# A change to a kernel

A Trainium2 kernel in Tile. Each change is traced through the code before it is run; then its result is given, and at the end why.

## The inputs

From the reference program:

~~~python
D_MODEL = 1024
BATCH = 1
SEQ = 256
DEPTH = 1
RET_HEADS = 8
RET_DK = 64
RET_DV = 128
RET_CHUNK = 128
DIFF_HEADS = 8
DIFF_DK = 64
DIFF_DV = 2 * DIFF_DK
Q_BLOCK = 128
EPS = 1e-6
RET_QK = RET_HEADS * RET_DK
RET_V = RET_HEADS * RET_DV
DIFF_QK = DIFF_HEADS * 2 * DIFF_DK
DIFF_V = DIFF_HEADS * DIFF_DV
IN_SPLITS = (RET_QK, RET_QK, RET_V, RET_V, DIFF_QK, DIFF_QK, DIFF_V, DIFF_V, D_MODEL, D_MODEL)
N_IN = 2 * RET_QK + 2 * RET_V + 2 * DIFF_QK + 2 * DIFF_V + 2 * D_MODEL
DEPTH_2 = 2
N_A = DEPTH_2 // 2
N_B = DEPTH_2 - N_A
N_HEADS = 16
HEAD_DIM = D_MODEL // N_HEADS
D_FF = 2816
CONV_WIDTH = 31
RMS_EPS = 1e-6
LN_EPS = 1e-5
HALF_STEP = 0.5
_drawn_inputs = setup_inputs
def setup_inputs(seed=0):
    out = dict(first_inputs(seed))
    for name, value in second_inputs(seed + 1).items():
        if name != "x":
            out[name + "_2"] = value
    return out
def setup_inputs(seed=0):
    import zlib
    import numpy as np
    out = dict(_drawn_inputs(seed))
    spreads = {}
    factors = {'ret_norm_g': 8.0,
     'diff_q_norm_g': 8.0,
     'diff_k_norm_g': 8.0,
     'diff_lq1': 200.0,
     'diff_lk1': 46.352,
     'diff_lq2': 8.0,
     'diff_lk2': 8.0,
     'diff_sub_norm_g': 8.0,
     'ffn1_norm_2': 5.305,
     'mix_norm_2': 4.666,
     'ffn2_norm_2': 6.256,
     'conv_b_pw1_2': 32.222,
     'conv_b_dw_2': 22.959,
     'conv_ln_g_2': 19.764,
     'conv_ln_b_2': 39.9,
     'conv_b_pw2_2': 28.198,
     'kv_norm_2': 18.5,
     'final_norm_2': 25.778}
    for name, (base, spread) in spreads.items():
        noise = np.random.default_rng([zlib.crc32(name.encode()), seed]).standard_normal(out[name].shape)
        drawn = base * np.exp(spread * noise) if base else spread * noise
        out[name] = __import__('jax').numpy.asarray(drawn.astype(out[name].dtype))
    for name, factor in factors.items():
        out[name] = (out[name] * factor).astype(out[name].dtype)
    return out
~~~

## The kernel

This version passes the check below. Parts that the changes do not touch are left out, as marked.

~~~python
from contextlib import ExitStack
import numpy as np
import concourse.bass as bass
import concourse.tile as tile
from concourse import mybir
F32 = mybir.dt.float32
F32R = mybir.dt.float32r
AF = mybir.ActivationFunctionType
ALU = mybir.AluOpType
AX = mybir.AxisListType
P = 128
S = 256
D = 1024
KD = D // P
DFF = 2816
KF = DFF // P
FSPLIT = (0, 8, 15, 22)
TAPS = 31
PAD = TAPS - 1
EPS = 1e-6
LN_EPS = 1e-5
NEG = -1.0e30
LAM_INIT = 0.2
SLOT = KD * P
_PCOLS = [
# ... lines 26 to 29 left out
PCOL = {}
NPC = 0
for _n, _w in _PCOLS:
    PCOL[_n] = NPC
    NPC += _w
_CCOLS = [("ident", 128), ("dist", 384), ("tri", 128), ("smask", 384), ("decay", 8 * 256)]
CCOL = {}
NCC = 0
# ... lines 38 to 40 left out
class Weights:
    def __init__(self, nc, raw, hi, lo, order, ahead_dma, ahead_split):
        self.nc, self.raw, self.hi, self.lo = nc, raw, hi, lo
        self.order = order
        self.ad, self.asp = ahead_dma, ahead_split
        self.raws, self.pairs = [], []
        self.pos = 0
    def _dma(self, i):
        ap = self.order[i]
        n = ap.shape[1] * ap.shape[2]
        t = self.raw.tile([P, SLOT], F32, tag="wraw", name=f"wraw{i}")
        self.nc.sync.dma_start(out=t[:, :n], in_=ap.rearrange("p a b -> p (a b)"))
        self.raws.append(t)
    def _split(self, i):
        ap = self.order[i]
        n = ap.shape[1] * ap.shape[2]
        r = self.raws[i]
        h = self.hi.tile([P, SLOT], F32R, tag="whi", name=f"whi{i}")
        l = self.lo.tile([P, SLOT], F32R, tag="wlo", name=f"wlo{i}")
        self.nc.scalar.activation(h[:, :n], r[:, :n], AF.Copy)
        self.nc.vector.tensor_tensor(l[:, :n], r[:, :n], h.bitcast(F32)[:, :n], op=ALU.subtract)
        self.raws[i] = None
        sh = dict(a=ap.shape[1])
        self.pairs.append((
            h[:, :n].rearrange("p (a b) -> p a b", **sh), l[:, :n].rearrange("p (a b) -> p a b", **sh)
        ))
    def fill(self):
        last = len(self.order)
        while len(self.pairs) < min(self.pos + self.asp, last):
            while len(self.raws) < min(len(self.pairs) + self.ad, last):
                self._dma(len(self.raws))
            self._split(len(self.pairs))
        while len(self.raws) < min(len(self.pairs) + self.ad, last):
            self._dma(len(self.raws))
    def next(self):
        self.fill()
        w = self.pairs[self.pos]
        self.pairs[self.pos] = None
        self.pos += 1
        return w
class Rows:
    def __init__(self, gens=()):
        self.q = list(gens)
    def add(self, g):
        self.q.append(g)
    def tick(self):
        for g in list(self.q):
            try:
                next(g)
            except StopIteration:
                self.q.remove(g)
    def drain(self):
        while self.q:
            self.tick()
def block_kernel(tc, A, out, taps=None):
    nc = tc.nc
    taps = taps or {}
    es = ExitStack()
    with es:
        body(es, tc, nc, A, out, taps)
def body(es, tc, nc, A, out, taps):
    PSUM = bass.MemoryType.PSUM
    const = es.enter_context(tc.tile_pool(name="const", bufs=1))
    rawp = es.enter_context(tc.tile_pool(name="rawp", bufs=5))
    hip = es.enter_context(tc.tile_pool(name="hip", bufs=5))
    lop = es.enter_context(tc.tile_pool(name="lop", bufs=5))
    xp = es.enter_context(tc.tile_pool(name="xp", bufs=1))
    small = es.enter_context(tc.tile_pool(name="small", bufs=2))
    plin = es.enter_context(tc.tile_pool(name="plin", bufs=3, space=PSUM))
    psc = es.enter_context(tc.tile_pool(name="psc", bufs=2, space=PSUM))
    pat = es.enter_context(tc.tile_pool(name="pat", bufs=2, space=PSUM))
    psm = es.enter_context(tc.tile_pool(name="psm", bufs=1, space=PSUM))
    es.enter_context(tc.manual_schedule())
    def tap(name, t, shape):
        if name in taps:
            nc.sync.dma_start(out=taps[name], in_=t)
    w_in = A["w_in"]
    order = []
# ... lines 119 to 131 left out
    def ffn_order(nm, l):
        o = []
        for f in range(KF):
            o += [A[nm + "g"][l, f], A[nm + "u"][l, f]]
        for n in range(KD):
            o += [A[nm + "d"][l, n][:, a:b, :] for a, b in zip(FSPLIT, FSPLIT[1:])]
        return o
    order += ffn_order("f1", 0)
    for c in range(KD):
# ... lines 141 to 146 left out
    order += [A["w_v"][c] for c in range(4)]
    order += [A["w_q"][c] for c in range(4, 8)]
    order += [A["w_v"][c] for c in range(4, 8)]
    order += [A["w_ao"][c] for c in range(KD)]
    order += ffn_order("f2", 1)
    W = Weights(nc, rawp, hip, lop, order, 5, 4)
    h = [xp.tile([P, S], F32, name=f"h{k}") for k in range(KD)]
    prm = const.tile([P, NPC], F32, name="prm")
    W._dma(0)
    nc.scalar.dma_start(out=prm, in_=A["params"])
    for k in range(KD):
        (nc.scalar if k % 2 else nc.gpsimd).dma_start(out=h[k], in_=A["x"][:, k, :])
    cst = const.tile([P, 1024], F32, name="cst")
    nc.gpsimd.dma_start(out=cst, in_=A["consts"][:, 0:1024])
    def pc(name, j=0):
        c = PCOL[name] + j
        return prm[:, c:c + 1]
    def cc(name):
        o, n = CCOL[name]
        return cst[:, o:o + n]
    ident = cc("ident")
    ones = const.tile([P, P], F32, name="ones")
    nc.vector.memset(ones, 1.0)
    epst = const.tile([P, 2], F32, name="epst")
    nc.vector.memset(epst[:, 0:1], EPS)
    nc.vector.memset(epst[:, 1:2], LN_EPS)
    half = const.tile([P, 2], F32, name="half")
    nc.vector.memset(half, 0.0)
    nc.vector.memset(half[0:64, 0:1], 1.0)
    nc.vector.memset(half[64:128, 1:2], 1.0)
    ident_r = const.tile([P, P], F32R, name="ident_r")
    nc.scalar.activation(ident_r, ident, AF.Copy)
    def mm(o, l, r, start, stop, **kw):
        nc.tensor.matmul(o, l, r, start=start, stop=stop, **kw)
    def mm3(o, wh, wl, xh, xl, start, stop, **kw):
        mm(o, wh, xh, start, False, **kw)
        mm(o, wh, xl, False, False, **kw)
        mm(o, wl, xh, False, stop, **kw)
    def split(dst_hi, dst_lo, src):
        nc.scalar.activation(dst_hi, src, AF.Copy)
        nc.vector.tensor_tensor(dst_lo, src, dst_hi.bitcast(F32), op=ALU.subtract)
    xpool = {"x": xp}
    def newx(tag):
        xp = xpool[tag]
        return (
            [xp.tile([P, S], F32R, tag=f"{tag}h{k}", name=f"{tag}h{k}") for k in range(KD)],
            [xp.tile([P, S], F32R, tag=f"{tag}l{k}", name=f"{tag}l{k}") for k in range(KD)],
        )
    class Norm:
        def __init__(self, targets, stats=True):
            self.targets = targets
            self.x = [newx(t) for t, _, _ in targets]
            self.stats = stats
            self.acc = None
        def chunk(self, k):
            for (tag, gn, gj), (xh, xl) in zip(self.targets, self.x):
                g = pc(gn, gj + k)
                nc.scalar.activation(xh[k], h[k], AF.Copy, scale=g)
                nc.vector.scalar_tensor_tensor(
                    out=xl[k], in0=h[k], scalar=g, in1=xh[k].bitcast(F32),
                    op0=ALU.mult, op1=ALU.subtract)
            if not self.stats:
                return
            if k == 0:
                self.acc = small.tile([P, S], F32, tag="nacc", name="nacc")
                nc.gpsimd.tensor_tensor(self.acc, h[k], h[k], op=ALU.mult)
            elif k < KD - 1:
                sq = small.tile([P, S], F32, tag="nsq", name="nsq")
                nc.gpsimd.tensor_tensor(sq, h[k], h[k], op=ALU.mult)
                nc.gpsimd.tensor_tensor(self.acc, self.acc, sq, op=ALU.add)
            else:
                self.sq = small.tile([P, S], F32, tag="nsq7", name="nsq7")
                nc.scalar.activation(self.sq, h[k], AF.Square)
        def finish(self):
            ss = psm.tile([P, 512], F32, tag="sm", name="ss")
            for t in range(2):
                for j, src in enumerate((self.acc, self.sq)):
                    mm(ss[:, t:t + 1], src[:, t * P:(t + 1) * P], ones[:, 0:1], j == 0, j == 1)
            r = small.tile([P, 2], F32, tag="rtok", name="rtok")
            nc.scalar.activation(r, ss[:, 0:2], AF.Sqrt, scale=1.0 / D, bias=epst[:, 0:1])
            self.rtok = small.tile([P, 2], F32, tag="rtok2", name="rtok2")
            nc.vector.reciprocal(self.rtok, r)
            rb = psm.tile([P, 512], F32, tag="sm", name="rb")
            for t in range(2):
                mm(rb[:, t * P:(t + 1) * P], self.rtok[:, t:t + 1].to_broadcast([P, P]), ident, True, True)
            self.R = small.tile([P, S], F32, tag="R", name="R")
            nc.scalar.activation(self.R, rb[:, 0:S], AF.Copy)
            self.R2 = self.R[:, None, :].to_broadcast([P, 2, S])
    bg = Rows()
    def lin1(ps, xh, xl, kn=KD):
        wh, wl = W.next()
        for k in range(kn):
            mm3(ps, wh[:, k, :], wl[:, k, :], xh[k], xl[k], k == 0, k == kn - 1)
        bg.tick()
    def lin2(ps, xh, xl, late=False, mid=None):
        if late:
            ws = [W.next(), W.next()]
            for c in range(2):
                wh, wl = ws[c]
                for k in range(KD - 1):
                    mm3(ps[:, c * S:(c + 1) * S], wh[:, k, :], wl[:, k, :], xh[k], xl[k],
                        c == 0 and k == 0, False)
            if mid is not None:
                mid()
            k = KD - 1
            for c in range(2):
                wh, wl = ws[c]
                mm3(ps[:, c * S:(c + 1) * S], wh[:, k, :], wl[:, k, :], xh[k], xl[k], False, c == 1)
            bg.tick()
            bg.tick()
        else:
            for c in range(2):
                wh, wl = W.next()
                for k in range(KD):
                    mm3(ps[:, c * S:(c + 1) * S], wh[:, k, :], wl[:, k, :], xh[k], xl[k],
                        c == 0 and k == 0, c == 1 and k == KD - 1)
                bg.tick()
    def lint():
        return plin.tile([P, 512], F32, tag="lin", name="lin")
    def two(ps):
        return ps.rearrange("p (a b) -> p a b", a=2)
    def linv(xh, xl, half_i, dst, rtok, tiles):
        ps = [lint(), lint()]
        for kq in range(tiles):
            wh, wl = W.next()
            for j in range(2):
                k = kq * 2 + j
                for t in range(2):
                    ts = slice(t * P, (t + 1) * P)
                    mm3(ps[t], xh[k][:, ts], xl[k][:, ts], wh[:, j, :], wl[:, j, :],
                        k == 0, k == KD - 1)
            bg.tick()
        for t in range(2):
            nc.scalar.activation(dst[:, t, half_i * 512:(half_i + 1) * 512], ps[t], AF.Copy,
                                 scale=rtok[:, t:t + 1])
    def rsqrt_rows(ss_ps, G, scale, pool):
        r = pool.tile([P, 2 * G], F32, tag="rr", name="rr")
        nc.scalar.activation(r, ss_ps[:, 0:2 * G], AF.Sqrt, scale=scale, bias=epst[:, 0:1])
        r2 = pool.tile([P, 2 * G], F32, tag="rr2", name="rr2")
        nc.vector.reciprocal(r2, r)
        tp = psm.tile([P, 512], F32, tag="sm", name="tp")
        for t in range(2):
            nc.tensor.transpose(tp[0:G, t * P:(t + 1) * P], r2[:, t * G:(t + 1) * G], ident)
        rh = pool.tile([G, S], F32R, tag=f"rh{G}", name="rh")
        rl = pool.tile([G, S], F32R, tag=f"rl{G}", name="rl")
        nc.scalar.activation(rh, tp[0:G, 0:S], AF.Copy)
        nc.vector.tensor_tensor(rl, tp[0:G, 0:S], rh.bitcast(F32), op=ALU.subtract)
        return rh, rl
    b1 = ExitStack()
    s8 = b1.enter_context(tc.tile_pool(name="s8", bufs=8))
    at1 = b1.enter_context(tc.tile_pool(name="at1", bufs=1))
    at2 = b1.enter_context(tc.tile_pool(name="at2", bufs=2))
    def big(name, dt=F32):
        return s8.tile([P, KD, S], dt, tag="s8", name=name)
    decay = at1.tile([P, 8, 256], F32, name="decay")
    nc.gpsimd.dma_start(out=decay, in_=A["consts"][:, 1024:].rearrange("p (a b) -> p a b", a=8))
    dist_r = at1.tile([P, 384], F32R, name="dist_r")
    nc.scalar.activation(dist_r, cc("dist"), AF.Copy)
    idh = at1.tile([P, 8, P], F32R, name="idh")
    for hd in range(8):
        nc.scalar.activation(idh[:, hd, :], ident, AF.Copy, scale=2.0 ** -(hd + 1))
    sel32 = s8.tile([32, 32, 64], F32R, tag="s8", name="sel32")
    nc.scalar.activation(sel32, ident[0:32, 0:32][:, :, None].to_broadcast([32, 32, 64]), AF.Copy)
    lam = at1.tile([P, 4], F32, name="lam")
    prod = at1.tile([P, 2], F32, name="prod")
    nc.vector.tensor_tensor(prod[:, 0:1], pc("lq1"), pc("lk1"), op=ALU.mult)
    nc.vector.tensor_tensor(prod[:, 1:2], pc("lq2"), pc("lk2"), op=ALU.mult)
    lps = psm.tile([P, 512], F32, tag="sm", name="lps")
    mm(lps[:, 0:2], ones, prod, True, True)
    nc.scalar.activation(lam[:, 0:2], lps[:, 0:2], AF.Exp)
    nc.vector.tensor_tensor(lam[:, 2:3], lam[:, 1:2], lam[:, 0:1], op=ALU.subtract)
    nc.vector.tensor_scalar(lam[:, 3:4], lam[:, 2:3], LAM_INIT, None, op0=ALU.subtract)
    qg = at1.tile([P, 1], F32, name="qg")
    nc.vector.tensor_scalar(qg, pc("q_g"), 0.125, None, op0=ALU.mult)
    subg = at1.tile([P, 8], F32, name="subg")
    sg0 = PCOL["sub_g"]
    nc.vector.tensor_scalar(subg, prm[:, sg0:sg0 + 8], 1.0 - LAM_INIT, None, op0=ALU.mult)
    n0 = Norm([("x", "norm_g", 0)])
    for k in range(KD):
        n0.chunk(k)
    xh, xl = n0.x[0]
    qd, kd = big("qd"), big("kd")
    ssd = pat.tile([P, 512], F32, tag="at", name="ssd")
    first = True
    for side, dst in enumerate((qd, kd)):
        for c in range(0, 8, 2):
            ps = lint()
            if first:
                lin2(ps, xh, xl, late=True, mid=n0.finish)
                first = False
            else:
                lin2(ps, xh, xl)
            nc.vector.tensor_tensor(dst[:, c:c + 2, :], two(ps), n0.R2, op=ALU.mult)
            for j in range(2):
                sq = at2.tile([P, S], F32, tag="sq", name="sq")
                nc.gpsimd.tensor_tensor(sq, dst[:, c + j, :], dst[:, c + j, :], op=ALU.mult)
                def stat(sq=sq, g=side * 16 + 2 * (c + j)):
                    yield
                    yield
                    for t in range(2):
                        mm(ssd[:, t * 32 + g:t * 32 + g + 2], sq[:, t * P:(t + 1) * P], half, True, True)
                bg.add(stat())
    vd = big("vd").rearrange("p (t a) s -> p t (a s)", t=2)
    od = big("od")
    ctx = {}
    def qk_norm():
        yield
        yield
        yield
        ctx["rows"] = rsqrt_rows(ssd, 32, 1.0 / 64, at1)
        yield
    def dhead(hd):
        rh, rl = ctx["rows"]
        bc = pat.tile([P, 512], F32, tag="at", name="bc")
        for side in range(2):
            g0 = side * 16 + 2 * hd
            sel = sel32[:, g0:g0 + 2, :].rearrange("p a b -> p (a b)")
            for j, m in enumerate((rh, rl)):
                mm(bc[:, side * S:(side + 1) * S], sel, m, side == 0 and j == 0, side == 1 and j == 1)
        for side, (dst, g) in enumerate(((qd, qg[:, 0:1]), (kd, pc("k_g")))):
            nc.vector.scalar_tensor_tensor(
                out=dst[:, hd, :], in0=dst[:, hd, :], scalar=g, in1=bc[:, side * S:(side + 1) * S],
                op0=ALU.mult, op1=ALU.mult)
        yield
        sc = [psc.tile([P, 512], F32, tag="sc", name="sc") for _ in range(2)]
        for j in range(2):
            pr = slice(64 * j, 64 * j + 64)
            mm(sc[j][:, 0:384], idh[:, hd, :], dist_r, True, False)
            mm(sc[j][:, 0:256], qd[pr, hd, P:S], kd[pr, hd, :], False, False)
            mm(sc[j][:, 256:384], qd[pr, hd, 0:P], kd[pr, hd, 0:P], False, True)
        yield
        pt = at2.tile([P, 2, 384], F32, tag="pt", name="pt")
        st = at2.tile([P, 16], F32, tag="st", name="st")
        for j in range(2):
            for t in range(2):
                cs = slice(0, 256) if t == 0 else slice(256, 384)
                i = 2 * j + t
                nc.vector.tensor_reduce(st[:, i:i + 1], sc[j][:, cs], axis=AX.X, op=ALU.max, negate=True)
                nc.scalar.activation(pt[:, j, cs], sc[j][:, cs], AF.Exp, bias=st[:, i:i + 1],
                                     accum_out=st[:, 4 + i:5 + i])
        yield
        nc.vector.reciprocal(st[:, 8:12], st[:, 4:8])
        nc.vector.tensor_scalar(st[:, 12:14], st[:, 10:12], lam[:, 3:4], None, op0=ALU.mult)
        at = at2.tile([P, 384], F32, tag="a", name="a")
        for t in range(2):
            cs = slice(0, 256) if t == 0 else slice(256, 384)
            nc.vector.tensor_scalar(at[:, cs], pt[:, 0, cs], st[:, 8 + t:9 + t], None, op0=ALU.mult)
            nc.vector.scalar_tensor_tensor(
                out=at[:, cs], in0=pt[:, 1, cs], scalar=st[:, 12 + t:13 + t], in1=at[:, cs],
                op0=ALU.mult, op1=ALU.add)
        yield
        tp = pat.tile([P, 512], F32, tag="at", name="tp")
        nc.tensor.transpose(tp[:, 0:128], at[:, 256:384], ident)
        nc.tensor.transpose(tp[:, 128:256], at[:, 0:128], ident)
        nc.tensor.transpose(tp[:, 256:384], at[:, 128:256], ident)
        aT = at2.tile([P, 384], F32, tag="aT", name="aT")
        nc.scalar.activation(aT, tp[:, 0:384], AF.Copy)
        yield
        pv = pat.tile([P, 512], F32, tag="at", name="pv")
        es_ = slice(hd * P, (hd + 1) * P)
        mm(pv[:, 0:256], vd[:, 0, es_], aT[:, 0:256], True, False)
        mm(pv[:, 128:256], vd[:, 1, es_], aT[:, 256:384], False, True)
        nc.scalar.activation(od[:, hd, :], pv[:, 0:256], AF.Copy)
        yield
    def dgroup():
        yield from qk_norm()
        for hd in range(8):
            live.append(dhead(hd))
            yield
            yield
        ctx["d_started"] = True
    live = []
    def run_live():
        while True:
            for g in list(live):
                try:
                    next(g)
                except StopIteration:
                    live.remove(g)
            if not live and ctx.get("d_started"):
                return
            yield
    bg.add(run_live())
    bg.add(dgroup())
    for hf in range(2):
        linv(xh, xl, hf, vd, n0.rtok, 4)
    qr, kr = at1.tile([P, 4, S], F32, name="qr"), at1.tile([P, 4, S], F32, name="kr")
    for dst in (qr, kr):
        for c in range(0, 4, 2):
            ps = lint()
            lin2(ps, xh, xl)
            nc.vector.tensor_tensor(dst[:, c:c + 2, :], two(ps), n0.R2, op=ALU.mult)
    vr = big("vr").rearrange("p (t a) s -> p t (a s)", t=2)
    for hf in range(2):
        linv(xh, xl, hf, vr, n0.rtok, 4)
    bg.drain()
    orr = big("orr")
    def rhead(hd):
        pr = slice(64 * (hd % 2), 64 * (hd % 2) + 64)
        c = hd // 2
        sc = psc.tile([P, 512], F32, tag="sc", name="sc")
        mm(sc[:, 0:256], kr[pr, c, 0:P], qr[pr, c, :], True, False)
        mm(sc[:, 256:384], kr[pr, c, P:S], qr[pr, c, P:S], False, True)
        yield
        wt = at2.tile([P, 384], F32, tag="a", name="wt")
        nc.vector.tensor_tensor(wt[:, 0:256], sc[:, 0:256], decay[:, hd, :], op=ALU.mult)
        nc.vector.tensor_tensor(wt[:, 256:384], sc[:, 256:384], decay[:, hd, 0:P], op=ALU.mult)
        yield
        pv = pat.tile([P, 512], F32, tag="at", name="pv")
        es_ = slice(hd * P, (hd + 1) * P)
        mm(pv[:, 0:256], vr[:, 0, es_], wt[:, 0:256], True, False)
        mm(pv[:, 128:256], vr[:, 1, es_], wt[:, 256:384], False, True)
        nc.scalar.activation(orr[:, hd, :], pv[:, 0:256], AF.Copy)
        yield
    def head_stats(src, ss):
        for hd in range(8):
            sq = at2.tile([P, S], F32, tag="sq", name="sq")
            nc.gpsimd.tensor_tensor(sq, src[:, hd, :], src[:, hd, :], op=ALU.mult)
            yield
            for t in range(2):
                mm(ss[:, t * 8 + hd:t * 8 + hd + 1], sq[:, t * P:(t + 1) * P], ones[:, 0:1], True, True)
    def gated(src, gate, gcol, rows, dh, dl):
        rh, rl = rows
        for hd in range(8):
            bc = pat.tile([P, 512], F32, tag="at", name="bc")
            sel = ident_r[0:8, hd:hd + 1].to_broadcast([8, P])
            mm(bc[:, 0:S], sel, rh, True, False)
            mm(bc[:, 0:S], sel, rl, False, True)
            nc.vector.scalar_tensor_tensor(out=src[:, hd, :], in0=src[:, hd, :], scalar=gcol(hd), in1=bc[:, 0:S],
                                           op0=ALU.mult, op1=ALU.mult)
            nc.gpsimd.tensor_tensor(src[:, hd, :], src[:, hd, :], gate[:, hd, :], op=ALU.mult)
            yield
            split(dh[:, hd, :], dl[:, hd, :], src[:, hd, :])
    def gates(dst, func):
        for c in range(0, 8, 2):
            ps = lint()
            lin2(ps, xh, xl)
            t = at2.tile([P, 2, S], F32, tag="pt", name="gt")
            nc.vector.tensor_tensor(t, two(ps), n0.R2, op=ALU.mult)
            nc.scalar.activation(dst[:, c:c + 2, :], t, func)
    gd = big("gd")
    ssd2 = pat.tile([P, 512], F32, tag="at", name="ssd2")
    def d_stats():
        yield from head_stats(od, ssd2)
        yield
        ctx["drows"] = rsqrt_rows(ssd2, 8, 1.0 / 128, at1)
    def r_all():
        for hd in range(8):
            yield from rhead(hd)
    bg.add(d_stats())
    gates(gd, AF.Silu)
    bg.drain()
    odh, odl = big("odh", F32R), big("odl", F32R)
    bg.add(gated(od, gd, lambda hd: subg[:, hd:hd + 1], ctx["drows"], odh, odl))
    bg.add(r_all())
    gr = big("gr")
    gates(gr, AF.Silu)
    mgr = big("mgr")
    gates(mgr, AF.Sigmoid)
    bg.drain()
    ssr = pat.tile([P, 512], F32, tag="at", name="ssr")
    def r_stats():
        yield from head_stats(orr, ssr)
        yield
        ctx["rrows"] = rsqrt_rows(ssr, 8, 1.0 / 128, at1)
    bg.add(r_stats())
    mgd = big("mgd")
    gates(mgd, AF.Sigmoid)
    bg.drain()
    orh, orl = big("orh", F32R), big("orl", F32R)
    bg.add(gated(orr, gr, lambda hd: pc("ret_g", hd), ctx["rrows"], orh, orl))
    m = mgd
    odhs, odls = [odh[:, k, :] for k in range(8)], [odl[:, k, :] for k in range(8)]
    for c in range(0, 8, 2):
        ps = lint()
        lin2(ps, odhs, odls)
        nc.vector.tensor_tensor(m[:, c:c + 2, :], two(ps), mgd[:, c:c + 2, :], op=ALU.mult)
    bg.drain()
    orhs, orls = [orh[:, k, :] for k in range(8)], [orl[:, k, :] for k in range(8)]
    mh, ml = big("mh", F32R), big("ml", F32R)
    for c in range(0, 8, 2):
        ps = lint()
        lin2(ps, orhs, orls)
        t = at2.tile([P, 2, S], F32, tag="pt", name="gt")
        nc.vector.tensor_tensor(t, two(ps), mgr[:, c:c + 2, :], op=ALU.mult)
        nc.vector.tensor_tensor(t, t, m[:, c:c + 2, :], op=ALU.add)
        split(mh[:, c:c + 2, :], ml[:, c:c + 2, :], t)
    mhs, mls = [mh[:, k, :] for k in range(8)], [ml[:, k, :] for k in range(8)]
    n1 = Norm([("x", "f1n", 0)])
    for c in range(0, 8, 2):
        ps = lint()
        lin2(ps, mhs, mls, late=(c == 0))
        for j in range(2):
            nc.vector.tensor_tensor(h[c + j], ps[:, j * S:(j + 1) * S], h[c + j], op=ALU.add)
            n1.chunk(c + j)
    for k in range(KD):
        tap(f"b1_{k}", h[k], None)
    b1.close()
    def ffn(norm, nxt):
        xh, xl = norm.x[0]
        with tc.tile_pool(name="mid", bufs=1) as midp, tc.tile_pool(name="ftmp", bufs=3) as ft:
            mh, ml = [], []
            for f in range(KF):
                ps = lint()
                lin2(ps, xh, xl, late=(f == 0), mid=norm.finish if f == 0 and norm.stats else None)
                t = ft.tile([P, 2, S], F32, tag="t", name="t")
                nc.vector.tensor_tensor(t, two(ps), norm.R2, op=ALU.mult)
                sg = ft.tile([P, S], F32, tag="sg", name="sg")
                nc.scalar.activation(sg, t[:, 0, :], AF.Silu)
                mf = ft.tile([P, S], F32, tag="mf", name="mf")
                nc.vector.tensor_tensor(mf, sg, t[:, 1, :], op=ALU.mult)
                a = midp.tile([P, S], F32R, name=f"mh{f}")
                b = midp.tile([P, S], F32R, name=f"ml{f}")
                split(a, b, mf)
                mh.append(a)
                ml.append(b)
            for n in range(KD):
                ps = lint()
                for f0, f1 in zip(FSPLIT, FSPLIT[1:]):
                    wh, wl = W.next()
                    for f in range(f0, f1):
                        k = f - f0
                        mm3(ps[:, 0:S], wh[:, k, :], wl[:, k, :], mh[f], ml[f], f == 0, f == KF - 1)
                nc.vector.scalar_tensor_tensor(out=h[n], in0=ps[:, 0:S], scalar=0.5, in1=h[n],
                                               op0=ALU.mult, op1=ALU.add)
                nxt(n)
    def conv(norm, nxt):
        xh, xl = norm.x[0]
        with tc.tile_pool(name="cv", bufs=1) as cv, tc.tile_pool(name="ct", bufs=3) as ct:
            glu = [cv.tile([P, PAD + S], F32, name=f"glu{c}") for c in range(KD)]
            y = [cv.tile([P, S], F32, name=f"y{c}") for c in range(KD)]
# ... lines 578 to 580 left out
            def tap_w(c, j):
                o = w0 + c * TAPS + j
                return prm[:, o:o + 1]
            mean = psc.tile([P, 512], F32, tag="sc", name="mean")
            om = cv.tile([P, P], F32, name="om")
            nc.vector.memset(om, 1.0 / D)
            def conv_chunk(c):
                nc.vector.tensor_scalar(y[c], glu[c][:, 0:S], tap_w(c, 0), pc("b_dw", c),
                                        op0=ALU.mult, op1=ALU.add)
                for j in range(1, TAPS):
                    nc.vector.scalar_tensor_tensor(out=y[c], in0=glu[c][:, j:j + S], scalar=tap_w(c, j), in1=y[c],
                                                   op0=ALU.mult, op1=ALU.add)
                    if j % 4 == 3:
                        yield
                mm(mean[:, 0:S], om, y[c], c == 0, c == KD - 1)
            def conv_all():
                for c in range(KD):
                    while c >= ctx["glu"]:
                        yield
                    yield from conv_chunk(c)
            ctx["glu"] = 0
            bg.add(conv_all())
            for c in range(KD):
                ps = lint()
                lin2(ps, xh, xl, late=(c == 0), mid=norm.finish if c == 0 else None)
                t = ct.tile([P, 2, S], F32, tag="t", name="t")
                nc.vector.tensor_tensor(t, two(ps), norm.R2, op=ALU.mult)
                sg = ct.tile([P, S], F32, tag="sg", name="sg")
# ... lines 609 to 613 left out
            mn = ct.tile([P, S], F32, tag="mn", name="mn")
            nc.scalar.activation(mn, mean[:, 0:S], AF.Copy)
            var = psc.tile([P, 512], F32, tag="sc", name="var")
            for c in range(KD):
                nc.vector.tensor_tensor(y[c], y[c], mn, op=ALU.subtract)
                sq = ct.tile([P, S], F32, tag="sq", name="sq")
                nc.scalar.activation(sq, y[c], AF.Square)
                for t in range(2):
                    mm(var[:, t:t + 1], sq[:, t * P:(t + 1) * P], ones[:, 0:1],
                       c == 0 and t == 0, c == KD - 1 and t == 1)
            r = ct.tile([P, 4], F32, tag="lr", name="lr")
            nc.scalar.activation(r[:, 0:2], var[:, 0:2], AF.Sqrt, scale=1.0 / D, bias=epst[:, 1:2])
            nc.vector.reciprocal(r[:, 2:4], r[:, 0:2])
            rb = psm.tile([P, 512], F32, tag="sm", name="rb")
            for t in range(2):
                mm(rb[:, t * P:(t + 1) * P], r[:, 2 + t:3 + t].to_broadcast([P, P]), ident, True, True)
            zh, zl = newx("x")
            for c in range(KD):
                nc.vector.tensor_tensor(y[c], y[c], rb[:, 0:S], op=ALU.mult)
                z = ct.tile([P, S], F32, tag="z", name="z")
                nc.scalar.activation(z, y[c], AF.Silu, scale=pc("ln_g", c), bias=pc("ln_b", c))
                split(zh[c], zl[c], z)
            for c in range(0, KD, 2):
                ps = lint()
                lin2(ps, zh, zl, late=(c == 0))
                for j in range(2):
                    n = c + j
                    nc.vector.scalar_tensor_tensor(out=h[n], in0=ps[:, j * S:(j + 1) * S], scalar=pc("b_pw2", n),
                                                   in1=h[n], op0=ALU.add, op1=ALU.add)
                    nxt(n)
    xpool["y"] = es.enter_context(tc.tile_pool(name="yp", bufs=1))
    n2 = Norm([("x", "mixn", 0)])
    ffn(n1, n2.chunk)
    for k in range(KD):
        tap(f"f1_{k}", h[k], None)
    n3 = Norm([("y", "f2n", 0)])
    conv(n2, n3.chunk)
    for k in range(KD):
        tap(f"cv_{k}", h[k], None)
    n4 = Norm([("x", "f1n", 8), ("y", "kvn", 0)])
    ffn(n3, n4.chunk)
    for k in range(KD):
        tap(f"f2_{k}", h[k], None)
    kvp = es.enter_context(tc.tile_pool(name="kvp", bufs=1))
    kt = kvp.tile([P, KD, S], F32, name="kt")
    kvh, kvl = n4.x[1]
    for c in range(0, KD, 2):
        ps = lint()
        lin2(ps, kvh, kvl, late=(c == 0), mid=n4.finish if c == 0 else None)
        nc.vector.tensor_tensor(kt[:, c:c + 2, :], two(ps), n4.R2, op=ALU.mult)
    kv_rtok = kvp.tile([P, 2], F32, name="kv_rtok")
    nc.vector.tensor_copy(kv_rtok, n4.rtok)
    n4.stats = False
    n5 = Norm([("x", "mixn", 8)])
    ffn(n4, n5.chunk)
    for k in range(KD):
        tap(f"l1f1_{k}", h[k], None)
    with tc.tile_pool(name="sa", bufs=1) as sa, tc.tile_pool(name="sb", bufs=2) as sb:
        qt = sa.tile([P, KD, S], F32, name="qt")
        vt = sa.tile([P, 2, D], F32, name="vt")
        ntri = sa.tile([P, P], F32, name="ntri")
        nc.vector.tensor_scalar(ntri, cc("tri"), -1.0, None, op0=ALU.mult)
        nones = sa.tile([P, P], F32, name="nones")
        nc.vector.memset(nones, -1.0)
        smask = sa.tile([P, 384], F32R, name="smask")
        nc.scalar.activation(smask, cc("smask"), AF.Copy)
        xpool["o"] = sa
        oh, ol = newx("o")
        wts = {}
        def shead(hd):
            pr = slice(64 * (hd % 2), 64 * (hd % 2) + 64)
            c = hd // 2
            z = psc.tile([P, 512], F32, tag="sc", name="z")
            mm(z[:, 0:384], ident_r, smask, True, False)
            mm(z[:, 0:256], kt[pr, c, 0:P], qt[pr, c, :], False, False)
            mm(z[:, 256:384], kt[pr, c, P:S], qt[pr, c, P:S], False, True)
            yield
            e = sb.tile([P, 384], F32, tag="e", name="e")
            nc.scalar.activation(e, z[:, 0:384], AF.Abs)
            nc.scalar.activation(e, e, AF.Exp, scale=-1.0)
            nc.scalar.activation(e, e, AF.Ln, bias=1.0)
            sp = sb.tile([P, 384], F32, tag="sp", name="sp")
            nc.vector.scalar_tensor_tensor(out=sp, in0=z[:, 0:384], scalar=0.0, in1=e, op0=ALU.max, op1=ALU.add)
            yield
            kw = dict(skip_group_check=True)
            mm(z[:, 0:256], ntri, sp[:, 0:256], False, False, **kw)
            mm(z[:, 128:256], nones, sp[:, 256:384], False, False, **kw)
            mm(z[:, 256:384], ntri, sp[:, 256:384], False, True, **kw)
            yield
            wt = sa.tile([P, 384], F32, tag="wt", bufs=10, name="wt")
            nc.scalar.activation(wt, z[:, 0:384], AF.Exp)
            wts[hd] = wt
        pvs = {}
        def spv(c):
            pv = pat.tile([P, 512], F32, tag="at", name="pv")
            for j in range(2):
                hd = 2 * c + j
                ds_ = slice(hd * 64, hd * 64 + 64)
                pr = slice(64 * j, 64 * j + 64)
                wt = wts.pop(hd)
                mm(pv[pr, 0:256], vt[:, 0, ds_], wt[:, 0:256], True, False)
                mm(pv[pr, 128:256], vt[:, 1, ds_], wt[:, 256:384], False, True)
            of = sb.tile([P, S], F32, tag="of", name="of")
            nc.vector.tensor_copy(of, pv[:, 0:256])
            split(oh[c], ol[c], of)
        def heads(cs):
            for c in cs:
                while c >= ctx["q"]:
                    yield
                a, b = shead(2 * c), shead(2 * c + 1)
                for _ in range(4):
                    for g in (a, b):
                        try:
                            next(g)
                        except StopIteration:
                            pass
                    yield
        def pvgen(cs, hf):
            for c in cs:
                while ctx["v"] <= hf or 2 * c + 1 not in wts:
                    yield
                yield
                spv(c)
                yield
# ... lines 738 to 766 left out
    with tc.tile_pool(name="fin", bufs=2) as fin:
        for k in range(KD):
            o = fin.tile([P, S], F32, tag="o", bufs=4, name="o")
# ... lines 770 to 774 left out
    def put(name, a):
        o, n = CCOL[name]
        c[:, o:o + n] = a.reshape(P, n)
# ... lines 778 to 780 left out
    dist = P + p - k
    dist = np.where(dist >= 0, -dist.astype(np.float64), -(2.0 ** 110))
# ... lines 783 to 785 left out
    sm = np.where(p < q, 0.0, NEG)
# ... lines 787 to 790 left out
    for hd in range(8):
# ... lines 792 to 795 left out
def _lay(w):
    k, n = w.shape[-2:]
    lead = w.shape[:-2]
    w = w.reshape(*lead, k // P, P, n // P, P)
    return np.moveaxis(w, [-4, -3, -2, -1], [-2, -3, -4, -1])
def _lay_v(w):
    return w.reshape(4, 2, P, 2, 512).transpose(3, 0, 2, 1, 4).reshape(8, P, 2, 512)
def _lay_down(w):
    return w.reshape(2, KF, P, KD, P).transpose(0, 3, 2, 1, 4)
def _cols(v):
    return np.asarray(v).reshape(-1, P).T
def layout(inp):
    g = {k: np.asarray(v) for k, v in inp.items()}
    A = {}
# ... lines 810 to 827 left out
    prm = np.zeros((P, NPC), np.float32)
    def put(name, a):
        prm[:a.shape[0], PCOL[name]:PCOL[name] + a.shape[1]] = a
# ... lines 831 to 833 left out
    for nm, src in (("q_g", "diff_q_norm_g"), ("k_g", "diff_k_norm_g")):
# ... lines 835 to 851 left out
def kernel(**inputs):
# ... lines 853 to 856 left out
    for name, a in layout(inputs).items():
        arrays[f"in_{name}_dram"] = a
        args[name] = nc.dram_tensor(f"in_{name}_dram", a.shape, mybir.dt.from_np(a.dtype), kind="ExternalInput").ap()
    out = nc.dram_tensor("out_0_dram", (P, KD, S), F32, kind="ExternalOutput").ap()
# ... lines 861 to 865 left out
~~~

## The check

Each version is built for the chip and then run in the instruction-level simulator with its race detector on. The run must end, and the outputs must be finite and agree with the reference within bounds. A version can fail by a data race, a semaphore race, a deadlock, NaN or inf, wrong values, a read of memory that it has not written, or a refusal by the build. The simulator fills memory that was never written with NaN and refuses most reads of bytes that still belong to an earlier tile. Tile gives a tile its slot at its first write; tiles of one tag take their slots in the order in which the code first writes them, while other ready work may be reordered; a deadlock over slots is found when the kernel is built.

## Change 1, to the kernel above

~~~diff
--- before.py
+++ after.py
@@ -72,6 +72,10 @@
             self._split(len(self.pairs))
         while len(self.raws) < min(len(self.pairs) + self.ad, last):
             self._dma(len(self.raws))
+    def fill1(self):
+        while len(self.raws) < 3:
+            self._dma(len(self.raws))
+        self._split(0)
     def next(self):
         self.fill()
         w = self.pairs[self.pos]
@@ -150,12 +154,13 @@
     order += [A["w_ao"][c] for c in range(KD)]
     order += ffn_order("f2", 1)
     W = Weights(nc, rawp, hip, lop, order, 5, 4)
-    h = [xp.tile([P, S], F32, name=f"h{k}") for k in range(KD)]
+    h_all = xp.tile([P, KD, S], F32, name="h_all")
+    h = [h_all[:, k, :] for k in range(KD)]
     prm = const.tile([P, NPC], F32, name="prm")
+    nc.scalar.dma_start(out=prm, in_=A["params"])
+    nc.sync.dma_start(out=h_all[:, 0:2, :], in_=A["x"][:, 0:2, :])
     W._dma(0)
-    nc.scalar.dma_start(out=prm, in_=A["params"])
-    for k in range(KD):
-        (nc.scalar if k % 2 else nc.gpsimd).dma_start(out=h[k], in_=A["x"][:, k, :])
+    nc.sync.dma_start(out=h_all[:, 2:8, :], in_=A["x"][:, 2:8, :])
     cst = const.tile([P, 1024], F32, name="cst")
     nc.gpsimd.dma_start(out=cst, in_=A["consts"][:, 0:1024])
     def pc(name, j=0):
@@ -170,12 +175,14 @@
     epst = const.tile([P, 2], F32, name="epst")
     nc.vector.memset(epst[:, 0:1], EPS)
     nc.vector.memset(epst[:, 1:2], LN_EPS)
-    half = const.tile([P, 2], F32, name="half")
-    nc.vector.memset(half, 0.0)
-    nc.vector.memset(half[0:64, 0:1], 1.0)
-    nc.vector.memset(half[64:128, 1:2], 1.0)
+    zsel = const.tile([P, 64], F32, name="zsel")
+    nc.gpsimd.memset(zsel, 0.0)
+    nc.gpsimd.memset(zsel[0:64, 31:32], 1.0)
+    nc.gpsimd.memset(zsel[64:128, 32:33], 1.0)
+    zone = const.tile([P, 16], F32, name="zone")
+    nc.gpsimd.memset(zone, 0.0)
+    nc.gpsimd.memset(zone[:, 7:8], 1.0)
     ident_r = const.tile([P, P], F32R, name="ident_r")
-    nc.scalar.activation(ident_r, ident, AF.Copy)
     def mm(o, l, r, start, stop, **kw):
         nc.tensor.matmul(o, l, r, start=start, stop=stop, **kw)
     def mm3(o, wh, wl, xh, xl, start, stop, **kw):
@@ -218,20 +225,19 @@
                 self.sq = small.tile([P, S], F32, tag="nsq7", name="nsq7")
                 nc.scalar.activation(self.sq, h[k], AF.Square)
         def finish(self):
+            nc.vector.tensor_tensor(self.acc, self.acc, self.sq, op=ALU.add)
             ss = psm.tile([P, 512], F32, tag="sm", name="ss")
+            mm(ss[:, 0:S], ones, self.acc, True, True)
+            self.R = small.tile([P, S], F32, tag="R", name="R")
+            nc.scalar.activation(self.R, ss[:, 0:S], AF.Sqrt, scale=1.0 / D, bias=epst[:, 0:1])
+            nc.vector.reciprocal(self.R, self.R)
+            self.R2 = self.R[:, None, :].to_broadcast([P, 2, S])
+        def tokens(self):
+            rt = pat.tile([P, 512], F32, tag="at", name="rt")
             for t in range(2):
-                for j, src in enumerate((self.acc, self.sq)):
-                    mm(ss[:, t:t + 1], src[:, t * P:(t + 1) * P], ones[:, 0:1], j == 0, j == 1)
-            r = small.tile([P, 2], F32, tag="rtok", name="rtok")
-            nc.scalar.activation(r, ss[:, 0:2], AF.Sqrt, scale=1.0 / D, bias=epst[:, 0:1])
-            self.rtok = small.tile([P, 2], F32, tag="rtok2", name="rtok2")
-            nc.vector.reciprocal(self.rtok, r)
-            rb = psm.tile([P, 512], F32, tag="sm", name="rb")
-            for t in range(2):
-                mm(rb[:, t * P:(t + 1) * P], self.rtok[:, t:t + 1].to_broadcast([P, P]), ident, True, True)
-            self.R = small.tile([P, S], F32, tag="R", name="R")
-            nc.scalar.activation(self.R, rb[:, 0:S], AF.Copy)
-            self.R2 = self.R[:, None, :].to_broadcast([P, 2, S])
+                mm(rt[:, t:t + 1], self.R[:, t * P:(t + 1) * P], ident[:, 0:1], True, True)
+            self.rtok = const.tile([P, 2], F32, tag="rtok", name="rtok")
+            nc.vector.tensor_copy(self.rtok, rt[:, 0:2])
     bg = Rows()
     def lin1(ps, xh, xl, kn=KD):
         wh, wl = W.next()
@@ -279,18 +285,13 @@
         for t in range(2):
             nc.scalar.activation(dst[:, t, half_i * 512:(half_i + 1) * 512], ps[t], AF.Copy,
                                  scale=rtok[:, t:t + 1])
-    def rsqrt_rows(ss_ps, G, scale, pool):
-        r = pool.tile([P, 2 * G], F32, tag="rr", name="rr")
-        nc.scalar.activation(r, ss_ps[:, 0:2 * G], AF.Sqrt, scale=scale, bias=epst[:, 0:1])
-        r2 = pool.tile([P, 2 * G], F32, tag="rr2", name="rr2")
-        nc.vector.reciprocal(r2, r)
-        tp = psm.tile([P, 512], F32, tag="sm", name="tp")
-        for t in range(2):
-            nc.tensor.transpose(tp[0:G, t * P:(t + 1) * P], r2[:, t * G:(t + 1) * G], ident)
+    def rsqrt_rows(ss, G, scale, pool):
+        r = pool.tile([G, S], F32, tag="rr", name="rr")
+        nc.scalar.activation(r, ss, AF.Sqrt, scale=scale, bias=epst[0:G, 0:1])
+        nc.vector.reciprocal(r, r)
         rh = pool.tile([G, S], F32R, tag=f"rh{G}", name="rh")
         rl = pool.tile([G, S], F32R, tag=f"rl{G}", name="rl")
-        nc.scalar.activation(rh, tp[0:G, 0:S], AF.Copy)
-        nc.vector.tensor_tensor(rl, tp[0:G, 0:S], rh.bitcast(F32), op=ALU.subtract)
+        split(rh, rl, r)
         return rh, rl
     b1 = ExitStack()
     s8 = b1.enter_context(tc.tile_pool(name="s8", bufs=8))
@@ -298,41 +299,47 @@
     at2 = b1.enter_context(tc.tile_pool(name="at2", bufs=2))
     def big(name, dt=F32):
         return s8.tile([P, KD, S], dt, tag="s8", name=name)
-    decay = at1.tile([P, 8, 256], F32, name="decay")
-    nc.gpsimd.dma_start(out=decay, in_=A["consts"][:, 1024:].rearrange("p (a b) -> p a b", a=8))
-    dist_r = at1.tile([P, 384], F32R, name="dist_r")
-    nc.scalar.activation(dist_r, cc("dist"), AF.Copy)
-    idh = at1.tile([P, 8, P], F32R, name="idh")
-    for hd in range(8):
-        nc.scalar.activation(idh[:, hd, :], ident, AF.Copy, scale=2.0 ** -(hd + 1))
-    sel32 = s8.tile([32, 32, 64], F32R, tag="s8", name="sel32")
-    nc.scalar.activation(sel32, ident[0:32, 0:32][:, :, None].to_broadcast([32, 32, 64]), AF.Copy)
-    lam = at1.tile([P, 4], F32, name="lam")
-    prod = at1.tile([P, 2], F32, name="prod")
-    nc.vector.tensor_tensor(prod[:, 0:1], pc("lq1"), pc("lk1"), op=ALU.mult)
-    nc.vector.tensor_tensor(prod[:, 1:2], pc("lq2"), pc("lk2"), op=ALU.mult)
-    lps = psm.tile([P, 512], F32, tag="sm", name="lps")
-    mm(lps[:, 0:2], ones, prod, True, True)
-    nc.scalar.activation(lam[:, 0:2], lps[:, 0:2], AF.Exp)
-    nc.vector.tensor_tensor(lam[:, 2:3], lam[:, 1:2], lam[:, 0:1], op=ALU.subtract)
-    nc.vector.tensor_scalar(lam[:, 3:4], lam[:, 2:3], LAM_INIT, None, op0=ALU.subtract)
-    qg = at1.tile([P, 1], F32, name="qg")
-    nc.vector.tensor_scalar(qg, pc("q_g"), 0.125, None, op0=ALU.mult)
-    subg = at1.tile([P, 8], F32, name="subg")
-    sg0 = PCOL["sub_g"]
-    nc.vector.tensor_scalar(subg, prm[:, sg0:sg0 + 8], 1.0 - LAM_INIT, None, op0=ALU.mult)
     n0 = Norm([("x", "norm_g", 0)])
     for k in range(KD):
         n0.chunk(k)
+        if k == 1:
+            W.fill1()
     xh, xl = n0.x[0]
+    def setup():
+        nc.scalar.activation(ident_r, ident, AF.Copy)
+        decay = at1.tile([P, 8, 256], F32, name="decay")
+        nc.gpsimd.dma_start(out=decay, in_=A["consts"][:, 1024:].rearrange("p (a b) -> p a b", a=8))
+        dist_r = at1.tile([P, 384], F32R, name="dist_r")
+        nc.scalar.activation(dist_r, cc("dist"), AF.Copy)
+        idh = at1.tile([P, 8, P], F32R, name="idh")
+        for hd in range(8):
+            nc.scalar.activation(idh[:, hd, :], ident, AF.Copy, scale=2.0 ** -(hd + 1))
+        sel32 = s8.tile([32, 32, 64], F32R, tag="s8", name="sel32")
+        nc.scalar.activation(sel32, ident[0:32, 0:32][:, :, None].to_broadcast([32, 32, 64]), AF.Copy)
+        lam = at1.tile([P, 4], F32, name="lam")
+        prod = at1.tile([P, 2], F32, name="prod")
+        nc.vector.tensor_tensor(prod[:, 0:1], pc("lq1"), pc("lk1"), op=ALU.mult)
+        nc.vector.tensor_tensor(prod[:, 1:2], pc("lq2"), pc("lk2"), op=ALU.mult)
+        lps = pat.tile([P, 512], F32, tag="at", name="lps")
+        mm(lps[:, 0:2], ones, prod, True, True)
+        nc.scalar.activation(lam[:, 0:2], lps[:, 0:2], AF.Exp)
+        nc.vector.tensor_tensor(lam[:, 2:3], lam[:, 1:2], lam[:, 0:1], op=ALU.subtract)
+        nc.vector.tensor_scalar(lam[:, 3:4], lam[:, 2:3], LAM_INIT, None, op0=ALU.subtract)
+        qg = at1.tile([P, 1], F32, name="qg")
+        nc.vector.tensor_scalar(qg, pc("q_g"), 0.125, None, op0=ALU.mult)
+        subg = at1.tile([P, 8], F32, name="subg")
+        sg0 = PCOL["sub_g"]
+        nc.vector.tensor_scalar(subg, prm[:, sg0:sg0 + 8], 1.0 - LAM_INIT, None, op0=ALU.mult)
+        return decay, dist_r, idh, sel32, lam, qg, subg
     qd, kd = big("qd"), big("kd")
-    ssd = pat.tile([P, 512], F32, tag="at", name="ssd")
     first = True
     for side, dst in enumerate((qd, kd)):
         for c in range(0, 8, 2):
             ps = lint()
             if first:
-                lin2(ps, xh, xl, late=True, mid=n0.finish)
+                lin2(ps, xh, xl)
+                n0.finish()
+                ssd = psm.tile([P, 512], F32, tag="sm", name="ssd")
                 first = False
             else:
                 lin2(ps, xh, xl)
@@ -343,9 +350,11 @@
                 def stat(sq=sq, g=side * 16 + 2 * (c + j)):
                     yield
                     yield
-                    for t in range(2):
-                        mm(ssd[:, t * 32 + g:t * 32 + g + 2], sq[:, t * P:(t + 1) * P], half, True, True)
+                    mm(ssd[0:32, 0:S], zsel[:, 31 - g:63 - g], sq, g == 0, g == 30)
                 bg.add(stat())
+        if side == 0:
+            decay, dist_r, idh, sel32, lam, qg, subg = setup()
+            n0.tokens()
     vd = big("vd").rearrange("p (t a) s -> p t (a s)", t=2)
     od = big("od")
     ctx = {}
@@ -353,7 +362,7 @@
         yield
         yield
         yield
-        ctx["rows"] = rsqrt_rows(ssd, 32, 1.0 / 64, at1)
+        ctx["rows"] = rsqrt_rows(ssd[0:32, 0:S], 32, 1.0 / 64, at1)
         yield
     def dhead(hd):
         rh, rl = ctx["rows"]
@@ -463,8 +472,7 @@
             sq = at2.tile([P, S], F32, tag="sq", name="sq")
             nc.gpsimd.tensor_tensor(sq, src[:, hd, :], src[:, hd, :], op=ALU.mult)
             yield
-            for t in range(2):
-                mm(ss[:, t * 8 + hd:t * 8 + hd + 1], sq[:, t * P:(t + 1) * P], ones[:, 0:1], True, True)
+            mm(ss[0:8, 0:S], zone[:, 7 - hd:15 - hd], sq, hd == 0, hd == 7)
     def gated(src, gate, gcol, rows, dh, dl):
         rh, rl = rows
         for hd in range(8):
@@ -485,11 +493,11 @@
             nc.vector.tensor_tensor(t, two(ps), n0.R2, op=ALU.mult)
             nc.scalar.activation(dst[:, c:c + 2, :], t, func)
     gd = big("gd")
-    ssd2 = pat.tile([P, 512], F32, tag="at", name="ssd2")
+    ssd2 = psm.tile([P, 512], F32, tag="sm", name="ssd2")
     def d_stats():
         yield from head_stats(od, ssd2)
         yield
-        ctx["drows"] = rsqrt_rows(ssd2, 8, 1.0 / 128, at1)
+        ctx["drows"] = rsqrt_rows(ssd2[0:8, 0:S], 8, 1.0 / 128, at1)
     def r_all():
         for hd in range(8):
             yield from rhead(hd)
@@ -504,11 +512,11 @@
     mgr = big("mgr")
     gates(mgr, AF.Sigmoid)
     bg.drain()
-    ssr = pat.tile([P, 512], F32, tag="at", name="ssr")
+    ssr = psm.tile([P, 512], F32, tag="sm", name="ssr")
     def r_stats():
         yield from head_stats(orr, ssr)
         yield
-        ctx["rrows"] = rsqrt_rows(ssr, 8, 1.0 / 128, at1)
+        ctx["rrows"] = rsqrt_rows(ssr[0:8, 0:S], 8, 1.0 / 128, at1)
     bg.add(r_stats())
     mgd = big("mgd")
     gates(mgd, AF.Sigmoid)
@@ -661,8 +669,8 @@
         ps = lint()
         lin2(ps, kvh, kvl, late=(c == 0), mid=n4.finish if c == 0 else None)
         nc.vector.tensor_tensor(kt[:, c:c + 2, :], two(ps), n4.R2, op=ALU.mult)
-    kv_rtok = kvp.tile([P, 2], F32, name="kv_rtok")
-    nc.vector.tensor_copy(kv_rtok, n4.rtok)
+    n4.tokens()
+    kv_rtok = n4.rtok
     n4.stats = False
     n5 = Norm([("x", "mixn", 8)])
     ffn(n4, n5.chunk)
~~~

### Trace

1. Hunks in order.
 - `Weights.fill1`: raw weight tiles 1 and 2, then split 0 (tags wraw, whi, wlo).
 - `h_all` [P,8,256] replaces eight h tiles; x comes in two sync DMAs; prm stays on the scalar queue.
 - `half` goes; `zsel` [P,64] and `zone` [P,16] come, with gpsimd memsets; the `ident_r` write moves.
 - `finish` uses one psm bank `ss` and writes R in place; `tokens` uses a pat bank and const tag rtok.
 - `rsqrt_rows` takes rows [G,S]; `rr` becomes [G,S]; rr2 and tp go.
 - Setup code becomes `setup()`, called after side 0; lps moves to pat.
 - ssd moves to psm; the stat matmul is now one accumulating matmul.
 - `head_stats`, ssd2 and ssr: the same in psm with `zone`.
 - n4: `tokens()` replaces the copy into kv_rtok.

2. `fill1`. `W._dma(0)` leaves raws=1. `while len(self.raws) < 3` adds 1 and 2, and `_split(0)` gives pairs=1. The first `next` has pos 0 and asp 4. It loops at pairs=1 with raws up to 6, so DMAs 3, 4 and 5 are issued. Raw has 5 slots, and tile 5 needs the slot of raw 0. Its readers, the two instructions of `_split(0)`, were already emitted. Then split 1 and DMA 6 follow, and so on. That is the old steady state: at most five unsplit raws. hi/lo hold pairs 0..3 in 5 slots. No cycle.

3. `h_all`. `h[k] = h_all[:, k, :]` is [P,256]. The DMAs cover 0:2 and 2:8, so all eight chunks are written before `n0.chunk(k)` reads them. Sources `A["x"][:, 0:2, :]` and `[:, 2:8, :]` match in shape. Is chunk 0 exposed to the second DMA? The bytes are disjoint, and Tile adds waits for overlapping ones. The in-place updates `out=h[n]` touch only slice n.

4. New constants. `zsel` is zeroed; column 31 is one on partitions 0..63 and column 32 on 64..127. Are the small memsets after the big one safe on GpSimd? The Trainium skill's GPSIMD page says core k serves its own 16 partitions of every instruction. The rewritten partitions were therefore zeroed by the same core, and 64 is a core boundary; the order of the overlapping writes still needs a wait, which Tile adds. PE readers get a Tile wait. `zone` column 7 is one everywhere.

5. `finish`. acc holds the squares of chunks 0..6 and `self.sq` those of chunk 7; the vector add gives the sum of 8. `mm(ss[:, 0:S], ones, self.acc, True, True)` yields, on every partition, the sum over 1024 features per token: [128,256], 1 KiB, one bank. Sqrt with scale 1/D and bias EPS, then the reciprocal in place, gives the R that the old transpose path built. For n0 the call comes after `lin2` and before the multiply by `n0.R2`. For the later norms in the printed code it is `mid`, after all chunks.

6. `tokens`. `self.R[:, t*P:(t+1)*P]` is stationary [128,128] and `ident[:, 0:1]` moving; the output for token q is R[0,q], which is the wanted row value. Two columns each start with True in one bank. Does the second damage the first? The Trainium skill's PSUM page says first_mm clears bits, not data; neither column accumulates again. `rt[:, 0:2]` is fully written before the copy.
 Const tag rtok has one slot. n0.rtok is last read by `linv(..., vr, n0.rtok, 4)`; the n4 allocation is written much later, so its release is already in the program. kv_rtok keeps that tile, and no printed call takes a third.

7. Indices of the stat matmul. g=0: `zsel[:, 31:63]` puts the ones at window columns 0 and 1. g=14: 17:49, columns 14 and 15. g=30: 1:33, columns 30 and 31. Each window is 32 wide within 64. Output is `ssd[0:32, 0:S]`, M=32, N=256. Other rows add zero. The group starts at `g == 0` and ends at `g == 30`.
 Can g=30 run before another g? Stats are queued in rising g, each passes two yields, and `tick` walks the list in order. Iteration c=0 adds g=0 and 2; the two ticks of c=2 use up the yields; the first tick of c=4 issues g=0, then 2. The last pair (28, 30) is issued on the third tick of linv. Order holds.

8. Reader of ssd. `qk_norm` has three yields and stands behind the stats in the queue, so `rsqrt_rows` runs on the fourth tick, after g=30. Row g there equals row g of the old transpose, so `sel32` still picks correctly. `bias=epst[0:G, 0:1]` starts at partition 0 like r. `split(rh, rl, r)` reads SBUF only, start partition 0 everywhere.

9. psm has one slot. Could a second "sm" tile be wanted while ssd is open? n0's ss is last read by its Sqrt before the first stat. lps and rt are now in pat, and tp is gone. ssd2 is first written after the drain that finished ssd's reads. ssr follows ssd2's `drows`, which was drained. n1.finish comes after ssr's drain. No overlap, and nothing else writes the bank while an accumulation is open.

10. pat has two slots. lps and rt are each read before dhead's bc; the banks formerly held by ssd, ssd2 and ssr are released, so pressure falls. The bank count stays 3+2+2+1 = 8.

11. Slots of `sq` (at2, 2 buffers). At side 0, c=6, the gpsimd squares wait for the stats of c=4, which PE issues in the first lin2 of side 1. `setup()` and `tokens()` now sit between. Does PE need anything behind the blocked gpsimd queue? The lps matmul needs ones and prod (memset and vector). rt needs R and ident, and cst's DMA was issued early. The blocked gpsimd queue holds only the decay DMA, which `rhead` first reads much later. PE reaches the stat matmul, so this closes without a cycle.

12. `setup` names. decay, dist_r, idh, sel32, lam, qg and subg are returned into body scope; dhead, rhead and gated run later. `ident_r` is first read in `gated`. sel32 is still one of eight s8 tiles (qd, sel32, kd, vd, od, vr, orr, gd); odh comes ninth, after drains that end qd, kd and sel32. The tag's count is unchanged.

13. `head_stats`. hd=0: `zone[:, 7:15]`, the one at column 0; hd=4: 3:11, column 4; hd=7: 0:8, column 7. Output is [8,256] with start at 0 and stop at 7. rsqrt_rows reads `[0:8, 0:S]`, matching `ident_r[0:8, hd:hd+1]` in gated. The extra yield comes before the read, and hd=7's matmul precedes it in program order.

14. Space in the b1 phase. Weights 61440, xp 24576, small 8192, const without prm 5456, s8 65536, at1 27196 (rr 1024, rh/rl 4096, qr/kr 8192, decay 8192, idh 4096, dist 1536, scraps 60), at2 14464: total 206860. prm's column list is left out; the 248 taps and the printed vectors suggest near 1600, giving about 208.4 kB against about 212,800. Net growth over the passing code is only about 0.8 KB (rr +768, rr2 -256, zsel and zone +320, minus scraps). It fits by about 4.4 kB, less some padding.

15. Left-out lines: the final norm and the use of kv_rtok are unseen; `finish` still provides R and R2, but no longer rtok. The printed lines show no other reader of rtok.

16. Weighing. No fault was found in data, slots or legality. The riskiest new access is the accumulating group in ssd, held open in the only psm slot; it closes through `lps = pat.tile(...)`, the pat tile in `tokens`, and the removal of tp. Residual doubts are SBUF room and an unseen rtok reader. The forecast is that the version passes.

Verdict before the run: it passes the check (chance of passing: 87 in 100).

### Result

The version passed the check.

## Why change 1 passed

A near version deadlocked:

~~~text
DeadlockException: Deadlock detected!
Tile wraw16_514 (needed by I-515, InstDMACopy from kernel.py::52) is waiting for a slot of tag 'wraw' of pool 'rawp' (bufs=5); all of that tag's slots are held by wraw11_308, wraw12_344, wraw13_376, wraw14_412, wraw15_444.
Tile sq_471 (needed by I-472, InstTensorTensor from kernel.py::349) is waiting for a slot of tag 'sq' (without tag= or offset=, a tile's tag is its name) of pool 'at2' (bufs=2); all of that tag's slots are held by sq_403, sq_405.
Tile lps_495 (needed by I-496, InstMatmult from kernel.py::187) is waiting for a slot of tag 'sm' of pool 'psm' (bufs=1); all of that tag's slots are held by ssd_267.
[cut]
~~~

From that version to this one:

~~~diff
--- before.py
+++ after.py
@@ -321,5 +321,5 @@
         nc.vector.tensor_tensor(prod[:, 0:1], pc("lq1"), pc("lk1"), op=ALU.mult)
         nc.vector.tensor_tensor(prod[:, 1:2], pc("lq2"), pc("lk2"), op=ALU.mult)
-        lps = psm.tile([P, 512], F32, tag="sm", name="lps")
+        lps = pat.tile([P, 512], F32, tag="at", name="lps")
         mm(lps[:, 0:2], ones, prod, True, True)
         nc.scalar.activation(lam[:, 0:2], lps[:, 0:2], AF.Exp)
~~~

The place most likely to break is the one-slot tag "sm" of `psm`. The change moves `ssd` there. It stays open from the stat matmul with `g == 0` to the one with `g == 30`, and is then read by the Sqrt in `rsqrt_rows`. `setup()` is called between the two sides, so its `lps` matmul stands inside that span. `lps = pat.tile([P, 512], F32, tag="at", name="lps")` gives it a slot elsewhere.

The near version differs only in that line. Its message says `lps_495` waits for "sm", whose slot `ssd_267` holds. Releasing `ssd` needs the remaining stat matmuls, which follow the `lps` matmul on PE. The waits of `sq_471` and `wraw16_514` are likely consequences: the `sq` slots wait for later stat matmuls, and the raw slots for splits queued behind blocked work. The rule, one slot released only after its last accessor, comes from the message and the code.

In the passing kernel `lps` was also in `psm`, but was read before `n0.finish`, while `ssd` lay in `pat`. The other possible claimants are also out: `tokens` uses `pat`, and `tp` in `rsqrt_rows` is gone. `ssd2` and `ssr` follow drains that end the earlier holder's reads.

On a chip. No chip run of this version is shown, and a pass in the simulator leaves that open.

The trace in hindsight. The forecast was right. Step 9 decided it, and step 16 named the same lines. Step 12 has one false count: "odh comes ninth". By first write the s8 order is qd, sel32, kd, vd, od, vr, gd, then odh as eighth and odl as ninth. `orr` is first written in `rhead`'s third step, after the first `split` into odh. The safety conclusion survives, since the drains precede both. Step 4's reason is false for `nc.gpsimd.memset(zsel[64:128, 32:33], 1.0)`: a Pool compute instruction counts its cores from the start partition of its operand, so core 0 serves partitions 64..79 there, while core 4 served them in the full memset. The rewritten partitions were therefore zeroed by other cores, and the order of the two writes needs a wait that the printed code does not show. Step 14's total rested on a guess of about 1600 bytes for prm, whose column list is left out; the pass settles that the space suffices. Step 15 rested on left-out lines; the pass settles that nothing there breaks the simulator run.

To carry over. When an accumulator that stays open across background steps moves into a one-slot PSUM tag, list every tile of that tag first written before the accumulator's last read, including those in setup code moved into that span.
